# A change to a kernel

A Trainium2 kernel in raw Bass. Each change is traced through the code before it is run; then its result is given, and at the end why.

## The inputs

From the reference program:

~~~python
D_MODEL = 1024
BATCH = 1
SEQ = 512
DEPTH = 2
DEC_BATCH = 1
DEC_SEQ = 256
PAST_LEN = 128
N_MEM = 256
EPS = 1e-6
S5_WIDTH = D_MODEL // 2
S5_GROUP = 16
S5_GROUPS = S5_WIDTH // S5_GROUP
S5_STATE = 64
GLA_HEADS = 4
GLA_DV = (D_MODEL // 2) // GLA_HEADS
GLA_DK = GLA_DV // 2
GLA_RANK = 16
GLA_TAU = 16.0
GLA_CHUNK = 64
GLA_QK = GLA_HEADS * GLA_DK
GLA_V = GLA_HEADS * GLA_DV
EV_COLS = S5_WIDTH + 2 * GLA_QK + 2 * GLA_V + 2 * GLA_RANK
EV_SPLITS = (S5_WIDTH, S5_WIDTH + GLA_QK, S5_WIDTH + 2 * GLA_QK,
             S5_WIDTH + 2 * GLA_QK + GLA_V, S5_WIDTH + 2 * GLA_QK + 2 * GLA_V)
DIFF_HEADS = 8
DIFF_DK = 64
DIFF_DV = 2 * DIFF_DK
Q_BLOCK = 128
X_HEADS = 4
X_DH = D_MODEL // X_HEADS
D_FF = 4 * D_MODEL
N_EVEN = (DEPTH + 1) // 2
N_ODD = DEPTH // 2
kernel_name = "hybrid_s5_gla_diffattn_encoder"
~~~

The reference program's inputs, by name, type and shape:

~~~text
x_prompt: float32 [1, 512, 1024]
x_sample: float32 [1, 256, 1024]
mem_prompt: float32 [1, 256, 1024]
mem_sample: float32 [1, 256, 1024]
norm_mix: float32 [2, 1024]
norm_cross: float32 [2, 1024]
norm_mem: float32 [2, 1024]
norm_mlp: float32 [2, 1024]
ev_w_in: float32 [1, 1024, 2080]
ev_w_out: float32 [1, 1024, 1024]
s5_lambda_re: float32 [1, 2, 32, 64]
s5_lambda_im: float32 [1, 2, 32, 64]
s5_log_step: float32 [1, 2, 32]
s5_b_re: float32 [1, 2, 32, 64, 16]
s5_b_im: float32 [1, 2, 32, 64, 16]
s5_c_re: float32 [1, 2, 32, 16, 64]
s5_c_im: float32 [1, 2, 32, 16, 64]
s5_d: float32 [1, 32, 16]
s5_w_glu: float32 [1, 512, 512]
gla_w_gate: float32 [1, 2, 16, 256]
gla_b_gate: float32 [1, 2, 256]
gla_norm: float32 [1, 128]
od_w_in: float32 [1, 1024, 3072]
od_w_out: float32 [1, 1024, 1024]
diff_q_norm: float32 [1, 64]
diff_k_norm: float32 [1, 64]
diff_lambda_q1: float32 [1, 64]
diff_lambda_k1: float32 [1, 64]
diff_lambda_q2: float32 [1, 64]
diff_lambda_k2: float32 [1, 64]
diff_norm: float32 [1, 128]
x_w_q: float32 [2, 1024, 1024]
x_w_kv: float32 [2, 1024, 2048]
x_w_o: float32 [2, 1024, 1024]
x_q_norm: float32 [2, 256]
x_k_norm: float32 [2, 256]
mlp_w1: float32 [2, 1024, 4096]
mlp_w2: float32 [2, 4096, 1024]
~~~

## The kernel

This version passes the check below. Parts that the changes do not touch are left out, as marked.

~~~python
import math
from collections import deque
from contextlib import ExitStack
from itertools import zip_longest
import numpy as np
import concourse.bass as bass
from concourse import mybir
F32 = mybir.dt.float32
F32R = mybir.dt.float32r
U8 = mybir.dt.uint8
ALU = mybir.AluOpType
ACT = mybir.ActivationFunctionType
AX = mybir.AxisListType
P = 128
D = 1024
KT = D // P
TP, TS = 512, 256
T = TP + TS
# ... lines 19 to 25 left out
G, NS, GC = 32, 64, 16
SC = 8
NCH = T // SC
GB = 8
NB = G // GB
LAG = 2 * SC - 1
POS = SC + 2
# ... lines 33 to 62 left out
        self.sem = ctx.enter_context(nc.semaphore(name))
# ... lines 64 to 69 left out
class Chain:
    def __init__(self, sig):
        self.sig = sig
        self.n = 0
        self.eng = None
        self.reg = None
    def start(self, eng):
        self.eng, self.n = eng, 0
# ... lines 78 to 83 left out
    def __call__(self, ins):
        ins.then_inc(self.sig.sem, 1)
        if self.reg is None:
            self.n += 1
            self.eng.wait_ge(self.sig.sem, self.sig.base + self.n)
        else:
            self.in_loop += 1
            self.eng.wait_ge(self.sig.sem, self.reg * self.per + (self.sig.base + self.n + self.in_loop))
# ... lines 92 to 94 left out
def build(nc, params, x_in, mem_in, wt_in, wglu_in, wgate_in, bc_in, tab_in, u_dram, y_dram, k_dram, v_dram, qk_dram, vog_dram,
          lr_dram, out):
    ctx = ExitStack()
    with ctx:
        def sb(name, shape, dt=F32, on=ctx):
            return on.enter_context(nc.sbuf_tensor(name, shape, dt))
        def sig(name):
            return Signal(ctx, nc, name)
        par = sb("par", [P, NPAR])
        x = sb("x", [P, KT, T])
        gains = sb("gains", [P, 16])
        ps = ctx.enter_context(nc.psum_tensor("ps", [P, 8, 512], F32))
        def pcol(name, lo=0, n=None):
            a, w = COLS[name]
            return par[:, a + lo:a + lo + (w if n is None else n)]
        ident, ones, ones64 = pcol("ident"), pcol("ones"), pcol("ones64")
        def banks(b, n=T):
            return ps[:, b:b + 2, :].rearrange("p b n -> p (b n)")[:, 0:n]
        dchain = sig("dchain")
        achain = sig("achain")
        dve_chain, act_chain = Chain(dchain), Chain(achain)
        wl_tail = [sig(f"wl{i}") for i in range(NRAW)]
        yd, lr_parked = sig("yd"), sig("lr_parked")
        wh_tail, wr_tail, td_tail = sig("wh"), sig("wr"), sig("td")
# ... lines 119 to 124 left out
        mix_h = sb("mix_h", [P, KT, T], F32R, on=over)
        mix_l = sb("mix_l", [P, KT, T], F32R, on=over)
# ... lines 127 to 129 left out
        def mixer_in():
# ... lines 131 to 137 left out
            lr = sb("lr", [32, T], on=fs)
            ub = sb("mix_u", [P, 4, T], on=fs)
# ... lines 140 to 145 left out
            bbar = sb("bbar", [P, 2, G, GC], on=fs)
            cc = sb("cc", [P, 2, G, GC], on=fs)
            qf = sb("qf", [P, 2, POS, G], on=fs)
            qr = sb("qr", [P, 2, SC, G], on=fs)
            tabs = sb("s5tabs", [P, 2 * (SC + 1) * G + 2 * G * GC], on=fs)
            pw = tabs[:, 0:2 * (SC + 1) * G].rearrange("p (i n g) -> p i n g", i=2, g=G)
            bin_ = tabs[:, 2 * (SC + 1) * G:].rearrange("p (i g c) -> p i g c", i=2, g=G)
            spare2 = [tabs[:, T * i:T * i + T] for i in range(2)]
            dd = sb("dd", [GC, G, GC], on=fs)
            chunkmask = sb("chunkmask", [P, NCH], on=fs)
            cl = sb("cl", [P, 2, GB, POS, GC], on=fs)
            vv = sb("vv", [P, 2, GB, P], on=fs)
            rot = [sb(n, [P, GB, NCH], on=fs) for n in ("rot_re", "rot_im")]
            sq3 = sb("sq3", [P, 3, T], on=fs)
            stage = sb("stage", [P, 3, T], on=fs)
            vst = sb("vst", [P, 2, T], on=fs)
            ubf = ub[:, :, :].rearrange("p k t -> p (k t)")
# ... lines 163 to 173 stand in the diff
            pair = [sq3[:, 0, :], sq3[:, 1, :], sq3[:, 2, :], vvf[:, 0, 0:T]]
            y0 = sq3[:, 0, :]
            stf = stage[:, :, :].rearrange("p k t -> p (k t)")
            vsf = vst[:, :, :].rearrange("p k t -> p (k t)")
            square = [stage[:, 0, :], stage[:, 1, :], stage[:, 2, :], cl[:, 0].rearrange("p g n c -> p (g n c)")[:, 0:T]]
            early = [ubf[:, TP * i:TP * i + TP] for i in range(6)] + [vsf[:, TP * i:TP * i + TP] for i in range(2)]
            mbuf = [vst[:, 0, 0:TP], vst[:, 1, 0:TP], stage[:, 0, 0:TP], stage[:, 1, 0:TP]]
            par_l, bc_l = sig("m_par"), sig("m_bc")
            xl = [sig(f"m_x{i}") for i in range(4)]
            wl = [sig(f"m_w{i}") for i in range(NRAW)]
            wh, wr, td, tf = sig("m_wh"), sig("m_wr"), sig("m_td"), sig("m_tf")
            p_in, p_out = sig("m_pin"), sig("m_pout")
            sqd, acd, ssum, sroot, an, ah, ar = (sig(f"m_{n}") for n in ("sqd", "acd", "ssum", "sroot", "an", "ah", "ar"))
            dec_ready = sig("m_dec")
            ud, ul, t_v, vt_done, vt_ready, cl_ready, lag_done, rt_copied, rt_ready, m_loaded = (sig(f"m_{n}") for n in (
                "ud", "ul", "tv", "vtd", "vtr", "cl", "lag", "rtc", "rtr", "ml"))
            bu_done, st_ready, y_done, y_copied, y_e, y_e2, yg_ready = (sig(f"m_{n}") for n in (
                "bu", "st", "yd", "yc", "ye", "ye2", "ygr"))
            vtile, vcopied = sig("m_vt"), sig("m_vc")
            low_read = sig("m_lowread")
            meml, msq, msum, mroot, man, mah, mar = (sig(f"m_mem{n}") for n in ("l", "sq", "sum", "root", "an", "ah", "ar"))
            parked = [sig(f"m_park{i}") for i in range(3)]
            v_parked = [sig(f"m_vpark{i}") for i in range(2)]
            def is_v(n):
                return 8 <= n < 12
            parks = list(range(4, 16))
            def n_parked(s, n):
                return 16 * sum(1 for t in parks if t < n and t % 3 == s and not is_v(t))
            def g3(a):
                return a.rearrange("p (g j) -> p g j", j=NCH)
# ... lines 204 to 207 left out
            def ts(o, a, s1, s2, op0, op1=None):
                dve_chain(nc.vector.tensor_scalar(o, a, s1, s2, op0, op1) if op1 is not None
                          else nc.vector.tensor_scalar(o, a, s1, s2, op0))
            def cmul(dr, di, ar_, ai, br, bi, t, conj=False, done=None):
# ... lines 212 to 220 left out
                if done is None:
# ... lines 222 to 224 left out
            def load_weight(eng, n):
                eng.dma_start(wraw[:, n % NRAW, :, :], wt_in[WT["ev"] + n].rearrange("p (k n) -> p k n", k=KT)).then_inc(wl[n % NRAW].sem, 16)
            def load_next(eng, n):
                if n + NRAW < NT:
                    load_weight(eng, n + NRAW)
                else:
                    m = n + NRAW - NT
                    eng.dma_start(wraw[:, n % NRAW, :, :], wt_in[WT["kv0"] + KV_ORDER[m]].rearrange("p (k n) -> p k n", k=KT))\
                        .then_inc(wl_tail[n % NRAW].sem, 16)
# ... lines 234 to 252 stand in the diff
                    sp.dma_start(lr_dram, lr[:, :]).then_inc(lr_parked.sem, 16)
                if n not in parks:
                    return
                if is_v(n):
                    sp.wait_ge(vcopied.sem, n - 7)
                    sp.dma_start(vog_dram[:, 0:4 * T].rearrange("p (j n) -> p j n", n=GH * DV)[:, :, (n - 8) * P:(n - 7) * P],
                                 vst[:, n % 2, :].rearrange("p (j n) -> p j n", n=P)).then_inc(v_parked[n % 2].sem, 16)
                else:
                    sp.wait_ge(tf.sem, 2 * n + 2)
                    dst = qk_dram[:, (n - 4) * T:(n - 3) * T] if n < 8 else vog_dram[:, (n - 8) * T:(n - 7) * T]
                    sp.dma_start(dst, stage[:, n % 3, :]).then_inc(parked[n % 3].sem, 16)
            def pe_tile(pe, n):
# ... lines 265 to 271 left out
                if n == NT - 1:
                    for z, (lo, hi) in enumerate(((0, TP), (TP, T))):
                        pe.wait_ge(tf.sem, 2 * n - 1 + z)
                        for k in range(KT):
                            last = nc.tensor.matmul(ps[0:m, z, 0:hi - lo], whi[:, n % NHI, k, 0:m], in_l[:, k, lo:hi], start=(k == 0), stop=False)
                    last.then_inc(low_read.sem, 1)
                    for z, (lo, hi) in enumerate(((0, TP), (TP, T))):
                        for k in range(KT):
                            nc.tensor.matmul(ps[0:m, z, 0:hi - lo], whi[:, n % NHI, k, 0:m], in_h[:, k, lo:hi], start=False, stop=False)
                            last = nc.tensor.matmul(ps[0:m, z, 0:hi - lo], wlo[:, n % NRAW, k, 0:m], in_h[:, k, lo:hi], start=False, stop=(k == KT - 1))
                        last.then_inc(td.sem, 1)
                    return
                for z, (lo, hi) in enumerate(((0, TP), (TP, T))):
                    if n >= 1:
                        pe.wait_ge(tf.sem, 2 * n - 1 + z)
                    for k in range(KT):
                        if n == 0 and z == 0:
                            pe.wait_ge(an.sem, k + 1)
                        if n < NAT:
                            last = nc.tensor.matmul(ps[:, z, 0:hi - lo], wraw[:, n % NRAW, k, :], x[:, k, lo:hi],
                                                    start=(k == 0), stop=(k == KT - 1))
                            continue
                        for j, (w_, x_) in enumerate(((whi[:, n % NHI], in_h), (whi[:, n % NHI], in_l), (wlo[:, n % NRAW], in_h))):
                            last = nc.tensor.matmul(ps[0:m, z, 0:hi - lo], w_[:, k, 0:m], x_[:, k, lo:hi],
# ... lines 296 to 306 left out
            def pe_vt(pe, b):
                pe.wait_ge(t_v.sem, b + 1)
                for i in range(2):
# ... lines 310 to 313 left out
                    last.then_inc(vt_done.sem, 1)
            def pe_lag(pe, b):
                pe.wait_ge(cl_ready.sem, b + 1)
                pe.wait_ge(vt_ready.sem, 2 * b + 2)
                for g in range(GB):
                    for z in range(2):
                        rows = slice(NS * z, NS * z + NS)
                        lo = 0 if z == 0 else 2
                        for i in range(2):
                            last = nc.tensor.matmul(banks(4 + 2 * z, 1024)[0:GC, g * P:(g + 1) * P], bbar[rows, i, GB * b + g, :],
                                                    cl[rows, i, g, lo:lo + SC, :].rearrange("p n c -> p (n c)"),
                                                    start=(i == 0), stop=(i == 1))
                last.then_inc(lag_done.sem, 1)
            def pe_bu(pe, b):
                pe.wait_ge(ul.sem, 16 * SC * (b + 1))
                if b == 0:
                    pe.wait_ge(rt_ready.sem, 1)
                else:
                    pe.wait_ge(vt_ready.sem, 2 * b + 2)
# ... lines 333 to 347 stand in the diff
                last.then_inc(y_done.sem, 1)
            def high(a, n):
                if n < NAT or n >= NT:
                    return
                a.wait_ge(wl[n % NRAW].sem, 16 * (n // NRAW + 1))
# ... lines 353 to 355 left out
            def act_tile(a, n):
                high(a, n + NHI - 1)
                for z, (lo, hi) in enumerate(((0, TP), (TP, T))):
                    a.wait_ge(td.sem, 2 * n + 1 + z)
                    src = ps[:, z, 0:hi - lo]
                    if n < 4:
                        dst, src = (ub[:, n, :].rearrange("p (s j) -> p s j", s=SC)[:, :, lo // SC:hi // SC],
                                    src.rearrange("p (j s) -> p s j", s=SC))
                    elif n == NT - 1:
                        dst, src = lr[:, lo:hi], ps[0:32, z, 0:hi - lo]
                    else:
                        dst = stage[:, n % 3, lo:hi]
# ... lines 368 to 372 left out
                    nc.scalar.activation(dst, src, ACT.Copy, scale=float(DK ** -0.5) if n in (4, 5) else 1.0).then_inc(tf.sem, 1)
# ... lines 374 to 386 left out
            def act_vt(a, b):
                for i in range(2):
                    a.wait_ge(vt_done.sem, 2 * b + i + 1)
                    if b == 0 and i == 0:
                        a.wait_ge(ud.sem, 16 * 4)
                    nc.scalar.activation(vT[:, i, :, :].rearrange("p g c -> p (g c)"), banks(6 - 2 * i, 1024), ACT.Copy)\
                        .then_inc(vt_ready.sem, 1)
            def act_dec(a, b):
                for g in range(GB):
                    last = nc.scalar.activation(g3(dec)[:, g, :], chunkmask[:, :], ACT.Copy, scale=S["r8"][:, GB * b + g:GB * b + g + 1])
# ... lines 397 to 409 left out
            lagf = banks(4, 1024)[0:GC].rearrange("c (g n d) -> c g n d", g=GB, n=SC)
            lagb = banks(6, 1024)[0:GC].rearrange("c (g n d) -> c g n d", g=GB, n=SC)
            def act_rt(a, b):
                a.wait_ge(lag_done.sem, b + 1)
                if b > 0:
                    a.wait_ge(m_loaded.sem, 16 * SC * b)
                nc.scalar.activation(rt[:, :, SC:LAG, :], lagf[:, :, 1:SC, :], ACT.Copy)
                nc.scalar.activation(rt[:, :, 0:SC, :], lagb, ACT.Copy).then_inc(rt_copied.sem, 1)
            def act_y(a, b):
                a.wait_ge(y_done.sem, b + 1)
                if b > 0:
                    a.wait_ge(yg_ready.sem, b)
                yp = banks(4, 1024).rearrange("p (g j) -> p g j", j=P)[:, :, 0:NCH]
                nc.scalar.activation(g3(ge), yp, ACT.Square, scale=math.sqrt(0.044715))
                nc.scalar.activation(g3(ysb), yp, ACT.Copy).then_inc(y_copied.sem, 1)
# ... lines 425 to 433 left out
            def dve_vv(v, b):
                spare = stf if b == 0 else ubf
                tc = [spare[:, GB * P * i:GB * P * i + GB * P] for i in range(2)]
                for h in range(2):
                    hs = slice(GB * b + 4 * h, GB * b + 4 * h + 4)
                    bb = [bbar[:, i, hs, :].unsqueeze(2).to_broadcast([P, 4, SC, GC]) for i in range(2)]
                    qq = [qr[:, i, :, hs].rearrange("p n g -> p g n").unsqueeze(3).to_broadcast([P, 4, SC, GC]) for i in range(2)]
                    ta = [t_[:, 512 * j:512 * j + 4 * P].rearrange("p (g n c) -> p g n c", g=4, n=SC) for t_ in tc for j in range(2)]
# ... lines 442 to 448 stand in the diff
                for h in halves:
                    hs = slice(GB * b + 4 * h, GB * b + 4 * h + 4)
                    cb = [cc[:, i, hs, :].unsqueeze(2).to_broadcast([P, 4, POS, GC]) for i in range(2)]
                    qb = [qf[:, i, :, hs].rearrange("p n g -> p g n").unsqueeze(3).to_broadcast([P, 4, POS, GC]) for i in range(2)]
                    o = [cl[:, i, 4 * h:4 * h + 4] for i in range(2)]
                    for i, op in ((0, ALU.add), (1, ALU.subtract)):
# ... lines 455 to 457 left out
                        if h == 1 and i == 1:
                            last.then_inc(cl_ready.sem, 1)
# ... lines 460 to 473 left out
            def dve_rt(v, b):
                v.wait_ge(rt_copied.sem, b + 1)
                dve_chain(nc.vector.tensor_tensor(rt[:, :, SC - 1, :], rt[:, :, SC - 1, :], lagf[:, :, 0, :], ALU.add))
                nc.vector.tensor_tensor(rt[:, :, SC - 1, :], rt[:, :, SC - 1, :], dd[:, GB * b:GB * b + GB, :], ALU.add)\
                    .then_inc(rt_ready.sem, 1)
            def dve_input(v, b):
                v.wait_ge(bu_done.sem, b + 1)
                bur = banks(4, 1024).rearrange("p (g j) -> p g j", j=P)[:, :, 0:NCH]
                bui = banks(6, 1024).rearrange("p (g j) -> p g j", j=P)[:, :, 0:NCH]
                er, ei = rot[0][:, :, :], rot[1][:, :, :]
                cmul(g3(z_[0]), g3(z_[1]), bur, bui, er, ei, [g3(t_) for t_ in tmpA], conj=True)
            def dve_scan(v, b):
# ... lines 486 to 490 left out
                nc.vector.tensor_tensor(g3(tmpA[0]), g3(z_[0]), er, ALU.mult)
                nc.vector.tensor_tensor(g3(tmpA[1]), g3(z_[1]), ei, ALU.mult)
                nc.vector.tensor_tensor(g3(tmpA[2]), g3(z_[0]), ei, ALU.mult)
                dve_chain(nc.vector.tensor_tensor(g3(tmpA[3]), g3(z_[1]), er, ALU.mult))
            def dve_states(v, b):
                for i, op in ((0, ALU.subtract), (1, ALU.add)):
                    o, a_, b_ = g3(z_[i]), g3(tmpA[2 * i]), g3(tmpA[2 * i + 1])
                    nc.vector.tensor_tensor(o[0:NS, :, 1:NCH], a_[0:NS, :, 0:NCH - 1], b_[0:NS, :, 0:NCH - 1], op)
                    dve_chain(nc.vector.tensor_tensor(o[NS:P, :, 0:NCH - 1], a_[NS:P, :, NCH - 2::-1], b_[NS:P, :, NCH - 2::-1], op))
                    nc.vector.memset(o[0:NS, :, 0:1], 0.0)
                    nc.vector.memset(o[NS:P, :, NCH - 1:NCH], 0.0)
                    nc.vector.memset(o[0:NS, :, TP // SC:TP // SC + 1], 0.0)
                    last = nc.vector.memset(o[NS:P, :, TP // SC - 1:TP // SC], 0.0)
# ... lines 504 to 507 left out
            def dve_gelu_end(v, b):
                v.wait_ge(y_e2.sem, b + 1)
                if b > 0:
                    v.wait_ge(yd.sem, 16 * SC * b)
                nc.vector.scalar_tensor_tensor(yg, ge, 1.0, ysb, ALU.add, ALU.mult).then_inc(yg_ready.sem, 1)
# ... lines 513 to 531 left out
            with nc.Block() as block:
                @block.sync
                def _(sp):
# ... lines 535 to 544 left out
                    sp.dma_start(bin_[:, :, :, :], bc_in[0:2].rearrange("i p (g c) -> p i g c", c=GC)).then_inc(bc_l.sem, 16)
                    sp.dma_start(cc[:, :, :, :], bc_in[2:4].rearrange("i p (g c) -> p i g c", c=GC)).then_inc(bc_l.sem, 16)
                    lo = TAB["chunkmask"][0]
                    sp.dma_start(chunkmask[:, :], tab_in[:, lo:lo + NCH]).then_inc(bc_l.sem, 16)
                    for n in range(2, NRAW):
                        load_weight(sp, n)
                    for n in range(4):
                        sp.wait_ge(tf.sem, 2 * n + 2)
                        sp.dma_start(u_dram[P * n:P * n + P].rearrange("p s j -> p (s j)"), ub[:, n, :]).then_inc(ud.sem, 16)
                    sp.wait_ge(ud.sem, 64)
                    sp.wait_ge(ar.sem, KT)
# ... lines 556 to 576 stand in the diff
                        sp.wait_ge(v_parked[i].sem, 32)
                    sp.wait_ge(lr_parked.sem, 16)
                @block.tensor
                def _(pe):
                    for i in range(4):
                        pe.wait_ge(acd.sem, i + 1)
                        nc.tensor.matmul(ps[:, 2, :], ones, pair[i][:, 0:512], start=(i == 0), stop=(i == 3))
                        last = nc.tensor.matmul(ps[:, 3, 0:TS], ones, pair[i][:, 512:T], start=(i == 0), stop=(i == 3))
# ... lines 585 to 604 left out
                    for b in range(1, NB):
# ... lines 606 to 622 left out
                def _(a):
                    act_chain.start(a)
                    a.wait_ge(par_l.sem, 16)
                    nc.scalar.activation(S["step"], pcol("lstep"), ACT.Exp).then_inc(p_in.sem, 1)
# ... lines 627 to 669 left out
                    for b in range(1, NB):
                        t1, t2, t3 = TILES[b]
                        act_vt(a, b)
                        act_dec(a, b)
                        tile(t1)
                        act_tanh(a, b - 1)
                        tile(t2)
# ... lines 677 to 682 stand in the diff
                            high_tail(a, 1)
                            for k in range(KT):
                                act_mem(a, k)
# ... lines 686 to 691 stand in the diff
                    dve_chain.start(v)
                    v.wait_ge(par_l.sem, 16)
                    v.wait_ge(p_in.sem, 1)
                    tt(S["zr"], pcol("lre"), S["step"], ALU.mult)
                    tt(S["zi"], pcol("lim"), S["step"], ALU.mult)
# ... lines 697 to 738 left out
                    for i in range(2):
                        nc.vector.memset(qf[0:NS, i, SC + 1, :], 0.0)
                        nc.vector.memset(qf[NS:P, i, 0, :], 0.0)
                        nc.vector.tensor_copy(qf[0:NS, i, 0:SC + 1, :], pw[0:NS, i, :, :])
                        nc.vector.tensor_copy(qf[NS:P, i, 1:POS, :], pw[NS:P, i, ::-1, :])
                        nc.vector.tensor_copy(qr[NS:P, i, :, :], pw[NS:P, i, 0:SC, :])
                        last = nc.vector.tensor_copy(qr[0:NS, i, ::-1, :], pw[0:NS, i, 0:SC, :])
# ... lines 746 to 748 left out
                    t3 = [sq3[:, 1 + i // 2, (i % 2) * 384:(i % 2) * 384 + 256].rearrange("p (g c) -> p g c", c=GC) for i in range(4)]
# ... lines 750 to 758 left out
                    v.wait_ge(t_v.sem, 1)
# ... lines 760 to 822 left out
        def trunk_tail(mem, ymem):
# ... lines 824 to 840 left out
            in_h = {"P": in_hP, "S": sb("in_hS", [P, KT, TS], F32R, on=fl)}
            in_l = {"P": in_lP, "S": sb("in_lS", [P, KT, TS], F32R, on=fl)}
# ... lines 843 to 965 left out
            class Gla:
# ... lines 967 to 977 left out
                def src(self, k):
# ... lines 979 to 1021 left out
            queue = deque()
            def later(*steps):
                queue.extend(steps)
# ... lines 1025 to 1044 left out
            def spaced(steps):
                return [s_ for st_ in steps for s_ in (st_, [])]
# ... lines 1047 to 1050 left out
            class Mlp:
                def __init__(self, g, layer, first, last):
                    self.order = []
                    for f in range(FB):
                        up = Up(g)
                        u = Product("up", g, WT[f"up{layer}{f}"], first.ready, up=up)
                        d = Product("res", g, WT[f"dn{layer}{f}"], up.ready, rhs=(hid_h[g], hid_l[g]), norm=last if f == FB - 1 else None)
# ... lines 1058 to 1066 left out
            def attach(first, steps):
                for j, st_ in enumerate(steps):
                    if first + j < len(slots):
                        slots[first + j][1].extend(st_)
                    else:
                        assert first + j == len(slots)
                        later(st_)
            def merged(*seqs):
                return [[e for part_ in row for e in part_] for row in zip_longest(*seqs, fillvalue=[])]
            def run_q(prod):
                run(prod)
                slots[-4][1].append(("qstat", prod, 0))
            def cross_early(prod, steps):
                assert not queue
                attach(len(slots) - 2, steps[:2])
                later([("qstat", prod, 1), *steps[2]], *steps[3:])
# ... lines 1083 to 1089 left out
            for st_ in scale[:4]:
                slots.append((None, st_))
            later(scale[4])
            memory(m1)
            gl = {g: Gla(g) for g in "SP"}
            gl["P"].after = m1
            units_ = [Unit(0, "S", 0, "A", 0), Unit(1, "S", 1, "A", 1536), Unit(2, "P", 0, "B", 0), Unit(3, "P", 1, "A", 0)]
            for o in range(4):
                attach(16 + o, [[("glu", o, 0)], [("glu", o, 1)], [("gsplit", gl["S"], o, o + 1)]])
            for u, at_ in zip(units_, ((1, 2, 3, 4, 5, 6, 7), range(6, 13), range(20, 27), range(25, 32))):
                for k, s_ in enumerate(at_):
                    attach(s_, [[("gla", u, k)]])
            attach(12, [[("ogload", "S", 2), ("wgluload",)]])
            for h in range(GH):
                attach(13 + 2 * h, [[("fin", gl["S"], h, 0)], [("fin", gl["S"], h, 1)]])
            attach(31, [[("ogload", "P", 4), ("gsplit", gl["S"], 4, 6)], [("gsplit", gl["S"], 6, 8)], [("xload",)]])
# ... lines 1106 to 1113 stand in the diff
            run(Product("res", "P", WT["eo"], gl["P"].ready, norm=nP))
            q = Product("q", "S", WT["q0"], nS.ready)
            later(*norm_steps(nP, FINE))
            run_q(q)
            qp = Product("q", "P", WT["q0"], nP.ready)
            a = Cross("S", 0)
            a.stats, a.q_first = q.stats, q.last + 1 - KT
            later([("qstat", q, 1)], *cross_steps(a))
# ... lines 1122 to 1126 left out
            run(Product("res", "S", WT["o0"], a.ready, norm=nS))
            later([], *norm_steps(nS, PAIRS))
            nP = Norm("P", "mlp0")
            run(Product("res", "P", WT["o0"], ap_.ready, norm=nP))
            nS1 = Norm("S", "mix1")
            mS = Mlp("S", 0, nS, nS1)
            later([], *spaced(norm_steps(nP, ONES)))
# ... lines 1134 to 1136 left out
            later([], *norm_steps(nS1, PAIRS))
# ... lines 1138 to 1144 left out
            later([], *diff_steps(dS, qkv))
            mP.run(21)
            later([("kvload", "S", 1, dS)])
            mP.run(1)
            nS = Norm("S", "cross1")
            run(Product("res", "S", WT["dout"], dS.ready, norm=nS))
            later([], *norm_steps(nS, PAIRS))
# ... lines 1152 to 1156 left out
            later([("qstat", q, 1)], *cross_steps(a))
            mP.run(18)
            assert not mP.order and not queue
            nS = Norm("S", "mlp1")
            nS.stat.bank = 7
            later([], *norm_steps(nP1, FINE))
            run(Product("res", "S", WT["o1"], a.ready, norm=nS))
            later([], [], [], *norm_steps(nS, ONES))
# ... lines 1165 to 1168 left out
            later([], *diff_steps(dP, qkv))
            mS.run(38)
            nP = Norm("P", "cross1")
            later([("kvload", "P", 1, dP)])
# ... lines 1173 to 1224 left out
            def load_kv(eng, g, layer):
                for i in range(2):
                    eng.wait_ge(kout[i].sem, (layer + 1) * 32 * XH // 2)
                    eng.wait_ge(vout[i].sem, (layer + 1) * 32 * KT // 2)
                eng.dma_start(km[g], k_dram[layer, GI[g]].rearrange("p (k m) -> p k m", k=KT)).then_inc(gs[g]["kvl"].sem, 16)
                eng.dma_start(vm[g], v_dram[layer, GI[g]].rearrange("p (j d) -> p j d", j=2)).then_inc(gs[g]["kvl"].sem, 16)
# ... lines 1231 to 1258 left out
            def pe_post(pe, t):
# ... lines 1260 to 1276 left out
                if prod.kind == "mem" and i >= KT:
# ... lines 1278 to 1281 left out
                    last.then_inc(z["vtr"].sem, 1)
# ... lines 1283 to 1287 left out
                if prod.kind == "qkv" and i >= 16:
# ... lines 1289 to 1293 left out
                    last.then_inc(z["vtr"].sem, 1)
# ... lines 1295 to 1399 left out
            def act_square(a, nm, i, src):
# ... lines 1401 to 1403 left out
                nc.scalar.activation(ring[nm.g][:, i % 2, :], src, ACT.Square).then_inc(z["sqd"].sem, 1)
            def act_tile(a, t):
# ... lines 1406 to 1412 left out
                elif prod.kind == "mem":
                    h, j = i % KT // 2, i % 2
                    a.wait_ge(td.sem, m + 1)
                    if i < KT:
                        if h >= 1:
                            a.wait_ge(z["vtr"].sem, prod.vtr + 2 * h - 1 + j)
# ... lines 1419 to 1434 left out
                elif prod.kind == "qkv":
# ... lines 1436 to 1438 left out
                    if i >= 18:
                        a.wait_ge(z["vtr"].sem, prod.vtr + i - 17)
                    if i < 16:
                        nc.scalar.activation(ring[g][:, i % 2, :], acc_ps, ACT.Square).then_inc(z["sqd"].sem, 1)
                        dst = (dq, dk)[i // 8][g][:, i % 8, :]
                        nc.scalar.activation(dst, acc_ps, ACT.Copy).then_inc(tf[b].sem, 1)
# ... lines 1445 to 1529 left out
            def dve_tile(v, t):
                prod, i, m = t
                g, z, b = prod.g, gs[prod.g], m % 2
                if prod.kind == "res":
                    if prod.w0 == WT["eo"] and i == 0:
                        v.wait_ge(xl[g].sem, 16)
                    v.wait_ge(td.sem, m + 1)
                    nc.vector.tensor_tensor(x[:, i, cols(g)], ps[:, b, 0:N[g]], x[:, i, cols(g)], ALU.add).then_inc(tf[b].sem, 1)
                    if prod.norm is not None:
                        dve_sum(v, prod.norm, i - 1)
                        if i == KT - 1:
                            dve_sum(v, prod.norm, i)
                elif prod.kind == "mem" and i < KT and i % 2 == 1:
                    v.wait_ge(z["sqd"].sem, prod.sq + i + 1)
                    nc.vector.tensor_tensor(ring[g][:, 1, :], ring[g][:, 0, :], ring[g][:, 1, :], ALU.add).then_inc(z["kad"].sem, 1)
                elif prod.kind == "up":
                    v.wait_ge(z["hx"].sem, prod.up.hx + i + 1)
                    nc.vector.tensor_tensor(hid_l[g][:, i, :], ps[:, b, 0:N[g]], hid_h[g][:, i, :].bitcast(F32), ALU.subtract)\
                        .then_inc(tf[b].sem, 1)
            def dve_post(v, t):
# ... lines 1550 to 1561 left out
                if prod.kind == "mem" and i >= KT:
                    v.wait_ge(z["vtr"].sem, prod.vtr + i - KT + 1)
# ... lines 1564 to 1569 left out
                if prod.kind == "qkv" and i < 16:
                    dve_stat(v, prod.stats[i])
                    dst = (dq, dk)[i // 8][g][:, i % 8, :]
                    gain = gains[:, 8 + i:9 + i] if i < 8 else pcol("dk")
                    nc.vector.scalar_tensor_tensor(dst, dst, gain, y[g][:, :], ALU.mult, ALU.mult).then_inc(z["ap"].sem, 1)
                if prod.kind == "qkv" and i >= 16:
                    v.wait_ge(z["vtr"].sem, prod.vtr + i - 15)
# ... lines 1577 to 1610 left out
            def dve_cross_out(v, a, t):
                g = a.g
                if 0 <= t - 2 < a.n:
# ... lines 1614 to 1617 left out
                    src = ps[:, 7, :].rearrange("p (j n) -> p j n", j=2)
# ... lines 1619 to 1684 left out
            def act_glu(a, o, k):
# ... lines 1686 to 1693 left out
                nc.scalar.activation(e_[:, TP:T], ps[:, b + 1, 0:TS], ACT.Exp, scale=-0.5).then_inc(glx.sem, 1)
# ... lines 1695 to 1697 left out
            def dve_glu(v, o, k):
# ... lines 1699 to 1701 left out
                if o >= 2:
                    v.wait_ge(gs["S"]["ah"].sem, gl["S"].ah + o - 1)
# ... lines 1704 to 1889 left out
                        a.wait_ge(oor.sem, 2 if gl_.g == "S" else 4)
# ... lines 1891 to 1907 left out
            def dve_finish(v, gl_, h, k):
                if k != 1:
                    return
                _, sig_, y_ = fbuf(gl_.g, h)
                dve_stat(v, gl_.stats[h])
                o = gl_.o(h)
                v.wait_ge(fsig.sem, gl_.an + h + 1)
                nc.vector.tensor_tensor(sig_, sig_, og[gl_.g][:, h, :], ALU.mult)
                dve_chain(nc.vector.scalar_tensor_tensor(o, o, pcol("gnorm"), y_, ALU.mult, ALU.mult))
                nc.vector.tensor_tensor(o, o, sig_, ALU.mult).then_inc(gs["F"]["an"].sem, 1)
            def act_split(a, gl_, lo, hi):
                z = gs[gl_.g]
                for k in range(lo, hi):
# ... lines 1921 to 1926 left out
                    nc.scalar.activation(in_h[gl_.g][:, k, :], gl_.src(k), ACT.Copy).then_inc(z["ah"].sem, 1)
# ... lines 1928 to 1933 left out
            def load_gates(a, g, n):
                a.wait_ge(ood.sem, n)
                a.dma_start(og[g], vog_dram[:, 4 * T:8 * T].rearrange("p (h t) -> p h t", h=GH)[:, :, cols(g)]).then_inc(ogl[g].sem, 16)
# ... lines 1937 to 1939 left out
            def load_x(a):
                a.wait_ge(ood.sem, 4)
                a.wait_ge(gs["S"]["ar"].sem, gl["S"].ar + KT)
# ... lines 1943 to 1945 left out
            with nc.Block() as block:
                @block.sync
                def _(sp):
                    sp.dma_start(lr, lr_dram).then_inc(lrl.sem, 16)
                    sp.wait_ge(yd.sem, 16 * SC * NB)
# ... lines 1951 to 1999 left out
                def _(a):
# ... lines 2001 to 2004 left out
                    for n_, (t, steps) in enumerate(slots):
# ... lines 2006 to 2027 left out
                        if before is not None:
                            act_post(a, before)
                        before = t
                        for step in steps:
# ... lines 2032 to 2047 left out
                            elif step[0] == "kvload":
                                if step[3] is None:
                                    a.wait_ge(gs["P"]["ar"].sem, gl["P"].ar + KT)
# ... lines 2051 to 2055 left out
                def _(v):
# ... lines 2057 to 2065 left out
                    for n_, (t, steps) in enumerate(slots):
# ... lines 2067 to 2070 left out
                        for step in steps:
                            if step[0] == "gla" and step[2] in (2, 5):
                                dve_gla(v, *step[1:])
                        early = before is not None and before[0].kind == "q"
                        if early:
                            dve_post(v, before)
                        if t is not None and t[2] + NHI - 2 < NT:
                            low(v, t[2] + NHI - 2)
                        for step in steps:
                            if step[0] == "nfin":
                                dve_fin(v, *step[1:])
                            elif step[0] == "cross":
                                dve_cross_max(v, *step[1:])
                                dve_cross_prob(v, *step[1:])
                            elif step[0] == "diff":
                                dve_diff_max(v, step[1], step[3])
# ... lines 2087 to 2100 stand in the diff
                        before = t
                        for step in steps:
                            if step[0] == "glu":
                                dve_glu(v, *step[1:])
                            elif step[0] == "nstat":
# ... lines 2106 to 2117 left out
def kernel(**inputs):
# ... lines 2119 to 2123 left out
    def cols(v):
        return v.reshape(-1, P).T
# ... lines 2126 to 2133 left out
    for name, src in (("dq", "diff_q_norm"), ("dk", "diff_k_norm")):
        put(name, _np.concatenate([w[src][0], w[src][0]])[:, None])
# ... lines 2136 to 2142 left out
    put("lstep", _np.repeat(w["s5_log_step"][0], NS, axis=0))
    put("s5d", w["s5_d"][0].T)
    put("eps", _np.full((P, 1), EPS, _np.float32))
    put("one", _np.ones((P, 1), _np.float32))
    mask = _np.ones((P, NCH), _np.float32)
    mask[:NS, [0, TP // SC]] = 0
    mask[NS:, [0, TS // SC]] = 0
# ... lines 2150 to 2153 left out
    b_ri = [w[n][0].transpose(0, 2, 1, 3).reshape(P, G * GC) for n in ("s5_b_re", "s5_b_im")]
    c_ri = [w[n][0].transpose(0, 3, 1, 2).reshape(P, G * GC) for n in ("s5_c_re", "s5_c_im")]
# ... lines 2156 to 2188 left out
    scratch = [nc.dram_tensor(n, (512, SC, NCH), F32, kind="Internal").ap() for n in ("u_scratch", "y_scratch")]
    scratch += [nc.dram_tensor(n, (DEPTH, 2, P, 2048), F32, kind="Internal").ap() for n in ("k_scratch", "v_scratch")]
    scratch += [nc.dram_tensor(n, (P, w_ * T), F32, kind="Internal").ap() for n, w_ in (("qk_scratch", 4), ("vog_scratch", 8))]
    scratch.append(nc.dram_tensor("lr_scratch", (32, T), F32, kind="Internal").ap())
# ... lines 2193 to 2197 left out
~~~

## The check

Each version is built for the chip and then run in the instruction-level simulator with its race detector on. The run must end, and the outputs must be finite and agree with the reference within bounds. A version can fail by a data race, a semaphore race, a deadlock, NaN or inf, wrong values, a read of memory that it has not written, or a refusal by the build. The simulator fills memory that was never written with NaN and refuses most reads of bytes that still belong to an earlier tile.

## Change 1, to the kernel above

~~~diff
--- before.py
+++ after.py
@@ -163,11 +163,11 @@
             vT = ubf[:, 0:2 * GB * P].rearrange("p (i g c) -> p i g c", i=2, g=GB)
             mt = ubf[:, 2 * GB * P:3 * GB * P].rearrange("p (g c) -> p g c", g=GB)
             xf = x[:, :, :].rearrange("p k t -> p (k t)")
-            u2 = x[:, 0, :].rearrange("p (g j) -> p g j", j=NCH)
             dec = x[:, 1, :]
             z_ = [x[:, 2, :], x[:, 3, :]]
             rt = xf[0:GC, 4 * T:4 * T + GB * LAG * GC].rearrange("p (g n c) -> p g n c", g=GB, n=LAG)
             free_words = xf[:, 4 * T + GB * LAG * GC:8 * T]
+            u2 = [w.rearrange("p (g j) -> p g j", j=NCH) for w in (x[:, 0, :], free_words[:, 0:T])]
             vvf = vv[:, :, :, :].rearrange("p i g c -> p i (g c)")
             tmpA = [spare2[0], vvf[:, 0, 0:T], vvf[:, 1, 0:T], spare2[1]]
             ysb, ge, yg = sq3[:, 0, :], sq3[:, 1, :], sq3[:, 2, :]
@@ -234,19 +234,19 @@
             def load_u(sp, b):
                 src = u_dram[P * b:P * b + P].rearrange("(g c) s j -> s c g j", c=GC)
                 for s in range(SC):
-                    sp.dma_start(u2[GC * s:GC * s + GC], src[s]).then_inc(ul.sem, 16)
-            def load_mt(sp, b):
-                sp.wait_ge(rt_ready.sem, b + 1)
+                    sp.dma_start(u2[b % 2][GC * s:GC * s + GC], src[s]).then_inc(ul.sem, 16)
+            def load_mt(eng, b, lo=0, hi=SC):
+                eng.wait_ge(rt_ready.sem, b + 1)
                 if b > 0:
-                    sp.wait_ge(y_done.sem, b)
-                for s in range(SC):
-                    sp.dma_start(mt[GC * s:GC * s + GC, :, :], rt[:, :, SC - 1 - s:2 * SC - 1 - s, :].rearrange("c g t d -> c g (t d)"))\
+                    eng.wait_ge(y_done.sem, b)
+                for s in range(lo, hi):
+                    eng.dma_start(mt[GC * s:GC * s + GC, :, :], rt[:, :, SC - 1 - s:2 * SC - 1 - s, :].rearrange("c g t d -> c g (t d)"))\
                         .then_inc(m_loaded.sem, 16)
-            def store_y(sp, b):
-                sp.wait_ge(yg_ready.sem, b + 1)
+            def store_y(eng, b, lo=0, hi=SC):
+                eng.wait_ge(yg_ready.sem, b + 1)
                 dst = y_dram[P * b:P * b + P].rearrange("(g c) t j -> t c g j", c=GC)
-                for s in range(SC):
-                    sp.dma_start(dst[s], g3(yg)[GC * s:GC * s + GC]).then_inc(yd.sem, 16)
+                for s in range(lo, hi):
+                    eng.dma_start(dst[s], g3(yg)[GC * s:GC * s + GC]).then_inc(yd.sem, 16)
             def park(sp, n):
                 if n == NT - 1:
                     sp.wait_ge(tf.sem, 2 * NT)
@@ -333,15 +333,15 @@
                 for i in range(2):
                     for g in range(GB):
                         o = banks(4 + 2 * i, 1024)[:, g * P:g * P + NCH]
-                        nc.tensor.matmul(o[0:NS], vT[:, i, g, 0:NS], u2[:, g, :], start=True, stop=True)
-                        last = nc.tensor.matmul(o[NS:P], vT[:, i, g, NS:P], u2[:, g, ::-1], start=True, stop=True)
+                        nc.tensor.matmul(o[0:NS], vT[:, i, g, 0:NS], u2[b % 2][:, g, :], start=True, stop=True)
+                        last = nc.tensor.matmul(o[NS:P], vT[:, i, g, NS:P], u2[b % 2][:, g, ::-1], start=True, stop=True)
                 last.then_inc(bu_done.sem, 1)
             def pe_y(pe, b):
                 pe.wait_ge(m_loaded.sem, 16 * SC * (b + 1))
                 pe.wait_ge(st_ready.sem, b + 1)
                 for g in range(GB):
                     o = banks(4, 1024)[:, g * P:g * P + NCH]
-                    nc.tensor.matmul(o, mt[:, g, :], u2[:, g, :], start=True, stop=False)
+                    nc.tensor.matmul(o, mt[:, g, :], u2[b % 2][:, g, :], start=True, stop=False)
                     for i in range(2):
                         last = nc.tensor.matmul(o, cl[:, i, g, 1:SC + 1, :].rearrange("p n c -> p (n c)"),
                                                 g3(z_[i])[:, g, :], start=False, stop=(i == 1))
@@ -442,7 +442,7 @@
                     o = [vv[:, i, 4 * h:4 * h + 4, :].rearrange("p g (n c) -> p g n c", n=SC) for i in range(2)]
                     cmul(o[0], o[1], bb[0], bb[1], qq[0], qq[1], ta, done=t_v if h else None)
             def dve_cl(v, b, halves=(0, 1)):
-                spare = stf if b == 0 else free_words
+                spare = stf if b == 0 else tmpA[0]
                 tmp = spare[:, 0:4 * POS * GC].rearrange("p (g n c) -> p g n c", g=4, n=POS)
                 if b > 0:
                     v.wait_ge(y_done.sem, b)
@@ -556,21 +556,23 @@
                     load_u(sp, 0)
                     park(sp, 4)
                     load_mt(sp, 0)
+                    load_u(sp, 1)
                     park(sp, 5)
                     park(sp, 6)
                     park(sp, 7)
                     for b in range(1, NB):
-                        sp.wait_ge(y_done.sem, b)
-                        load_u(sp, b)
                         if b > 1:
                             park(sp, TILES[b - 1][2])
                         store_y(sp, b - 1)
                         t1, t2, t3 = TILES[b]
                         park(sp, t1)
-                        load_mt(sp, b)
+                        load_mt(sp, b, 0, SC // 2)
+                        if b + 1 < NB:
+                            sp.wait_ge(y_done.sem, b)
+                            load_u(sp, b + 1)
                         park(sp, t2)
                     park(sp, NT - 1)
-                    store_y(sp, NB - 1)
+                    store_y(sp, NB - 1, 0, SC // 2)
                     for i in range(3):
                         sp.wait_ge(parked[i].sem, n_parked(i, NT))
                     for i in range(2):
@@ -677,6 +679,8 @@
                         act_rt(a, b)
                         if b == NB - 1:
                             high_tail(a, 0)
+                        load_mt(a, b, SC // 2, SC)
+                        if b == NB - 1:
                             load_mem(a)
                         tile(t3)
                         if b == NB - 1:
@@ -686,6 +690,7 @@
                         act_y(a, b)
                     act_tanh(a, NB - 1)
                     nc.scalar.preload_act_table_set("natural_log_exp_and_others")
+                    store_y(a, NB - 1, SC // 2, SC)
                     act_chain.close()
                 @block.vector
                 def _(v):
@@ -1106,8 +1111,8 @@
             for h in range(GH):
                 attach(32 + h, [[("fin", gl["P"], h, 0)], [("fin", gl["P"], h, 1)]])
             nS = Norm("S", "cross0")
-            queue[0].append(("gsplit", gl["P"], 0, 2))
-            later(*[[("gsplit", gl["P"], k, k + 2)] for k in range(2, KT, 2)], [("kvload", "S", 0, None)], [("kvload", "P", 0, None)])
+            later([("gsplit", gl["P"], 0, 2)], [], [("gsplit", gl["P"], 2, 4)], [], [("gsplit", gl["P"], 4, 6)], [("gsplit", gl["P"], 6, 8)],
+                  [("kvload", "S", 0, None), ("kvload", "P", 0, None)])
             run(Product("res", "S", WT["eo"], gl["S"].ready, norm=nS))
             nP = Norm("P", "cross0")
             later([], *norm_steps(nS, PAIRS))
@@ -2087,14 +2092,18 @@
                                 dve_diff_prob(v, step[1], step[3])
                             elif step[0] == "gla" and step[2] not in (2, 5):
                                 dve_gla(v, *step[1:])
-                            elif step[0] == "fin":
-                                dve_finish(v, *step[1:])
                             elif step[0] == "gsplit":
                                 dve_split(v, *step[1:])
+                        first = t is not None and t[0].kind == "res"
+                        if first:
+                            dve_tile(v, t)
+                        for step in steps:
+                            if step[0] == "fin":
+                                dve_finish(v, *step[1:])
                         for step in steps:
                             if step[0] == "gla":
                                 dve_gla_post(v, *step[1:])
-                        if t is not None:
+                        if t is not None and not first:
                             dve_tile(v, t)
                         if before is not None and not early:
                             dve_post(v, before)
~~~

### Trace

1. The diff, hunk by hunk.
 - `u2` becomes two buffers: x[:, 0, :] and the first 768 words of `free_words`.
 - `load_u` writes `u2[b % 2]` and increments `ul`. `load_mt` and `store_y` gain an engine and a range; semaphores `m_loaded` and `yd`.
 - `pe_bu` and `pe_y` read `u2[b % 2]`.
 - `dve_cl` takes `tmpA[0]` as scratch for b > 0, instead of `free_words`.
 - SP program: `load_u(sp, 1)` moves to just after `load_mt(sp, 0)`. Later loads follow half of `load_mt(b)`. The last `store_y` is halved.
 - ACT program: issues the other half of `load_mt` for b >= 1 and the other half of the last `store_y`.
 - Tail schedule: gsplit and kvload steps of group P are spread out.
 - DVE tail: "fin" moves behind `dve_tile` for "res" tiles.

2. Do the new operands fit? `rt` covers words 4*768 = 3072 to 3072 + 8*15*16 = 4992 of `xf`, so `free_words` is 4992 to 6144, 1152 words. `u2[1]` takes 768 of them, clear of `rt`, x[:, 0] and `z_`. In `dve_cl`, POS = 10, so the scratch is 4*10*16 = 640 words. `tmpA[0]` is `spare2[0]`, 768 words. Both fit.

3. Is x words 4992 to 5760 free when `load_u(sp, 1)` writes it? The earlier SP waits include `sp.wait_ge(ud.sem, 64)`, which follows tiles 0 to 3, and `sp.wait_ge(ar.sem, KT)`. These are the same gates that free x[:, 0] and `rt` for overwriting. `dve_cl` at b = 0 uses `stf`, and at b >= 1 no longer touches `free_words`. Among the printed lines nothing else uses it.

4. Is `tmpA[0]` in use during `dve_cl`? `dve_cl(b)` begins with `v.wait_ge(y_done.sem, b)`, so batch b-1 has finished with its temporaries. `dve_input`, `dve_scan`, `dve_states` and `dve_cl` are all on VectorE. Whether a half of `dve_cl` falls between `dve_scan` and `dve_states` of one batch depends on left-out call lines. No fault can be shown.

5. Buffer reuse of `u2`. In the loop at b = 1, SP waits `y_done >= 1` and then loads u(2) into `u2[0]`; the last reader of u(0) there is `pe_y(0)`, which increments `y_done` to 1. At b = 2 it waits 2 and loads u(3) into `u2[1]`, last read by `pe_y(1)`. At b = 3 nothing is loaded. The bytes are protected against overwriting.

6. The counts on `ul`. Each `load_u` issues 8 DMAs of 16, so 128. `pe_bu(b)` waits `16 * SC * (b + 1)`: 128, 256, 384, 512. Formerly `load_u(sp, b)` came after `y_done >= b`, so all of u(b-1) had been waited for and consumed before another increment of `ul` was issued. That removed wait was what separated the batches on this semaphore.

7. Can `ul` now receive increments of u(1) before u(0) has landed? The SP sequence is `load_u(sp, 0)`, `park(sp, 4)`, `load_mt(sp, 0)`, `load_u(sp, 1)`. `park(sp, 4)` waits `tf >= 10`, a projection tile using banks 0 and 1. `load_mt(sp, 0)` waits `rt_ready >= 1` only, since b = 0 skips `y_done`. `rt_ready` comes from `dve_rt`, which waits `rt_copied`, from `act_rt`, which waits `lag_done`; `pe_lag` reads `bbar` and `cl`. None of that chain reads u. SP itself never waits on `ul`.

8. Could `pe_bu(0)`, the consumer, be what orders them? It waits `ul >= 128` and then `rt_ready >= 1`; the latter is the same event that releases SP to `load_mt(0)` and `load_u(1)`. So `lag` precedes `bu` at b = 0, and SP can pass `rt_ready` while PE still stands at `ul >= 128`. The only other route would be tile 4 coming after `pe_bu(0)` on PE, so that `park(sp, 4)` implied it. The PE lines are left out. SP parks tile 4 before `load_mt(0)` and tiles 5 to 7 after it, which suggests tile 4 runs early, ahead of the Toeplitz load.

9. Does issue on the same SP queue order the increments? The Trainium skill's DMA page says completion is not FIFO per issuing engine, and that two DMAs in flight sharing one semaphore can let a threshold pass before the earlier one has fully landed. By hand: if seven of the u(0) copies give 112 and the eighth has given 8, then 8 engine completions of u(1) bring `ul` to 128. `pe_bu(0)` then reads 16 partitions of x[:, 0] not yet fully written. The wait of 128 can be met by different increments. The kernel elsewhere keeps a semaphore per in-flight slot: `wl[n % NRAW]`, `parked[n % 3]`, `v_parked[n % 2]`. `ul` is one semaphore for two slots.

10. Does the same occur for u(2) against u(1)? SP at b = 1 passes `rt_ready >= 2`, hence `lag(1)`. For b > 0 `pe_bu` waits `vt_ready` after `ul`, not `rt_ready`, so it probably precedes `pe_lag(b)` on PE; then `ul >= 256` has been met before. The order is left out, so the first trip is the clear place.

11. `m_loaded` and `yd` shared by two queues. `pe_y(b)` waits `128 * (b + 1)`, the sum of both halves. The next batch's `load_mt` needs `rt_ready(b + 2)`, which follows `act_rt(b + 1)` waiting for `m_loaded >= 128 * (b + 1)`. So batches never mix. For `yd`, `dve_gelu_end(b)` waits `128 * b` before `yg` is rewritten, and the tail's SP waits `16 * SC * NB`, the total. These counts close.

12. Could ACT hang in `load_mt(a, b, 4, 8)`? It follows `act_rt(b)`, so `rt_copied` is given, and `dve_rt` needs nothing later from ACT in its printed lines. `y_done >= b` belongs to the previous batch. ACT may issue HWDGE copies. No cycle appears.

13. The tail. The attach assertion with the former `queue[0]` puts fin(P, 3, 1) in the first queued slot. The new splits follow in the next seven, with kvload after (6, 8). In the first "res" slot `dve_tile` now precedes that fin; the tile is group S from `gl["S"].ready`, so it does not need the P finish. The splits still follow every P finish.

14. Weighing: the space, reuse and tail questions close on their lines. What stays open is `ul`: batches 0 and 1 are both in flight on one semaphore, while `pe_bu(0)` waits for 128. It recurs on every run as an unordered increment against a wait, whereas wrong bytes would need an unlucky schedule. The forecast is a semaphore race on `ul`, with some doubt over the unseen PE order and over how the checker treats one queue.

Verdict before the run: it fails with a semaphore race (chance of passing: 27 in 100).

### Result

The version failed with a semaphore race.

~~~text
SemaphoreRace: SP (I-96) increments semaphore 138:m_ul from 128 to 144 and is not ordered after PE (I-469)'s wait for it >= 128, which can be met by SP (I-77) (incremented it to 16), SP (I-78) (incremented it to 32), SP (I-79) (incremented it to 48), SP (I-80) (incremented it to 64), SP (I-81) (incremented it to 80), SP (I-82) (incremented it to 96), SP (I-83) (incremented it to 112), SP (I-84) (incremented it to 128) and also by SP (I-78) (incremented it to 32), SP (I-79) (incremented it to 48), SP (I-80) (incremented it to 64), SP (I-81) (incremented it to 80), SP (I-82) (incremented it to 96), SP (I-83) (incremented it to 112), SP (I-84) (incremented it to 128) and this update: on hardware the wait may pass after either.
~~~

## Trying a fix

Steps 7 to 9 found it: I-77 to I-84 are the eight u(0) copies, I-96 is the first u(1) copy, and I-469 is the wait of `pe_bu(0)` for 128. SP must see each earlier batch landed before incrementing `m_ul` again; later loads need this too.

~~~diff
--- before.py
+++ after.py
@@ -233,4 +233,6 @@
                         .then_inc(wl_tail[n % NRAW].sem, 16)
             def load_u(sp, b):
+                if b > 0:
+                    sp.wait_ge(ul.sem, 16 * SC * b)
                 src = u_dram[P * b:P * b + P].rearrange("(g c) s j -> s c g j", c=GC)
                 for s in range(SC):
~~~

Each later `load_u` now follows all 128 * b increments that `pe_bu(b - 1)` counts, so no new one can stand in for them. SP waits only on copies it issued itself, so no cycle arises; both buffers and the early load stay. No semaphore or space is added. The doubt is a second fault hidden so far: left-out uses of `free_words` or `tmpA[0]`, the split `m_loaded` and `yd` queues, or the tail's new order. Chance of passing: 80 in 100.

The patched version passed the check.

The run confirms that waiting for the earlier batches closes the race; the patched version was not run on a chip. The patch cures the fault, but u(0) and u(1) can no longer be in flight together. The try's "must" is too strong: a semaphore per buffer would also do. "Later loads need this too" is not shown: step 10 finds it probable that for b >= 1 `pe_bu(b)` precedes `pe_lag(b)` on PE. Then the load of u(b + 1), which comes after `load_mt(b)`, already follows the wait of `pe_bu(b)`. That PE order is left out, and no run tested those loads alone.

## Why change 1 failed

For a `>=` wait, an increment that the wait did not count is safe when it is ordered after that wait or after the increments it counted. The race message applies this rule, and the Trainium skill's DMA page supports it: one shared semaphore does not tell two batches in flight apart. Before the change, `sp.wait_ge(y_done.sem, b)` put each load behind its predecessor's consumer. A chip could be harmed by stale bytes of x[:, 0]; not run.

The trace in hindsight. The forecast was right, by the real cause. Steps 6 to 9 decided it.



Step 1 is false where it says that the kvload steps of group P are spread out: only the gsplit steps are. The two kvload steps, one for group S and one for group P, go from two queue entries into one. The forecast does not rest on this.

Steps 4, 8, 10 and 13 rested on left-out call order or queue contents. The first result settles the doubt of step 8: tile 4's park does not order the pair. The patched version keeps the scratch and tail edits of steps 4 and 13 unchanged.

To carry over. When a load is moved ahead of its old wait to fill a second buffer, check whether that wait also kept two batches of DMA increments apart on a shared semaphore, and whether the consumer's threshold can now be met by the later batch.
